# A change to a kernel

A Trainium2 kernel in Tile for eight cores. Each change is traced through the code before it is run; then its result is given, and at the end why.

## The inputs

From the reference program:

~~~python
D_MODEL = 2048
BATCH = 1
SEQ = 256
DEPTH = 1
D_MIX = D_MODEL
HEAD_DIM = 128
N_Q_HEADS = 8
N_KV_HEADS = 2
GROUP = N_Q_HEADS // N_KV_HEADS
ATTN_W = N_Q_HEADS * HEAD_DIM
LRU_W = D_MIX - ATTN_W
LRU_BLOCKS = 8
LRU_BW = LRU_W // LRU_BLOCKS
LRU_C = 8.0
CONV_W = 4
CONV_LEFT = 2
D_FF = 5632
PLE_DIM = 256
GRID_W = 64
ROPE_THETA = 10000.0
AXIS_DIM = HEAD_DIM // 2
Q_BLOCK = 128
EPS = 1e-6
IN_COLS = ATTN_W + 2 * N_KV_HEADS * HEAD_DIM + 2 * LRU_W
kernel_name = "hymba_style_bidir_attn_rglru_macaron_layer"
~~~

The reference program's inputs, by name, type and shape, before any split over the cores:

~~~text
x: bfloat16 [1, 256, 2048]
p: bfloat16 [1, 1, 256, 256]
norm_ffn1: bfloat16 [1, 2048]
w1_ffn1: bfloat16 [1, 2048, 5632]
w3_ffn1: bfloat16 [1, 2048, 5632]
w2_ffn1: bfloat16 [1, 5632, 2048]
norm_mix: bfloat16 [1, 2048]
w_in: bfloat16 [1, 2048, 3584]
q_norm: bfloat16 [1, 128]
k_norm: bfloat16 [1, 128]
conv_w: bfloat16 [1, 4, 1024]
conv_b: bfloat16 [1, 1024]
lru_wa: bfloat16 [1, 2, 8, 128, 128]
lru_ba: bfloat16 [1, 2, 8, 128]
lru_wi: bfloat16 [1, 2, 8, 128, 128]
lru_bi: bfloat16 [1, 2, 8, 128]
lru_lambda: bfloat16 [1, 2, 1024]
w_out: bfloat16 [1, 2048, 2048]
norm_ffn2: bfloat16 [1, 2048]
w1_ffn2: bfloat16 [1, 2048, 5632]
w3_ffn2: bfloat16 [1, 2048, 5632]
w2_ffn2: bfloat16 [1, 5632, 2048]
norm_ple: bfloat16 [1, 2048]
w_ple_gate: bfloat16 [1, 2048, 2048]
w_ple_proj: bfloat16 [1, 256, 2048]
norm_final: bfloat16 [2048]
~~~

## The kernel

This version passes the check below. Parts that the changes do not touch are left out, as marked.

~~~python
import math
import numpy as np
import concourse.bass as bass
from concourse import mybir
BF = mybir.dt.bfloat16
F16 = mybir.dt.float16
F32 = mybir.dt.float32
AF = mybir.ActivationFunctionType
OP = mybir.AluOpType
AX = mybir.AxisListType
A8 = ("core_a", "core_b", "hbm")
EPS = 1e-6
S = 2.0 ** -7
SM = 2.0 ** -4
def input_shard_spec():
    col = (None, None, A8)
    return {
        "w1_ffn1": col, "w3_ffn1": col, "w2_ffn1": (None, A8, None),
        "w1_ffn2": col, "w3_ffn2": col, "w2_ffn2": col,
        "w_out": col, "w_ple_gate": col, "w_ple_proj": col,
        "norm_mix": (None, A8), "norm_ffn1": (None, A8), "x": (None, None, A8), "norm_ffn2": (None, A8), "norm_ple": (None, A8),
        "norm_final": (A8,),
        "conv_w": col, "conv_b": (None, A8),
        "lru_wa": (None, None, A8, None, None), "lru_wi": (None, None, A8, None, None),
        "lru_ba": (None, None, A8, None), "lru_bi": (None, None, A8, None),
        "lru_lambda": col,
    }
def _rope_tables():
    tok = np.arange(256)
    inv = (10000.0 ** (-np.arange(0, 64, 2, dtype=np.float32) / 64)).astype(np.float32)
    ang = np.concatenate([(tok // 64)[:, None].astype(np.float32) * inv, (tok % 64)[:, None].astype(np.float32) * inv], axis=1)
    c, s = np.cos(ang).astype(np.float32), np.sin(ang).astype(np.float32)
    cc = np.repeat(c, 2, axis=1)
    ss = np.stack([-s, s], axis=-1).reshape(256, 128)
    tab = np.stack([cc, ss], axis=1).reshape(2, 128, 2, 128).transpose(1, 0, 2, 3)
    return np.ascontiguousarray(tab)
XC = [(0, 2), (2, 2), (4, 2), (6, 2), (8, 2), (10, 2), (12, 4)]
def kernel(tc, ins, outs):
    nc = tc.nc
    out = outs[0]
    ins = {k: (v if isinstance(v, bass.AP) else v[tuple(slice(None) for _ in v.shape)]) for k, v in ins.items()}
    V, A, P, T = nc.vector, nc.scalar, nc.gpsimd, nc.tensor
    def dve(out_, a, s1, op0, s2=None, op1=None):
        if op1 is None:
            return V.tensor_scalar(out_, a, s1, None, op0)
        return V.tensor_scalar(out_, a, s1, s2, op0, op1)
    dep = mybir.DependencyInfo(mybir.DependencyClass.Sync, mybir.DependencyReason.DATA)
    def after(a, b):
        tc.add_manual_dep(a.ins, b.ins.name, dep, reason="pace")
    queue = []
    def ld(dst, src, pace=None, hold=None):
        d = nc.sync.dma_start(out=dst, in_=src)
        if pace and len(queue) >= pace:
            after(d, queue[-pace])
        if hold is not None:
            after(d, hold)
        queue.append(d)
        return d
    from contextlib import ExitStack
    with ExitStack() as es:
        wp = es.enter_context(tc.sbuf_pool(name="wp", bufs=1))
        ap = es.enter_context(tc.sbuf_pool(name="ap", bufs=1))
        tp = es.enter_context(tc.sbuf_pool(name="tp", bufs=2))
        fp = es.enter_context(tc.sbuf_pool(name="fp", bufs=10))
        pp = es.enter_context(tc.psum_pool(name="pp", bufs=8))
        es.enter_context(tc.manual_schedule(engines={mybir.EngineType.PE, mybir.EngineType.SP, mybir.EngineType.Pool}))
        def ps(shape=(128, 512), dt=F32):
            return pp.tile(list(shape), dt, name="ps", tag="ps")
        def sb(name, shape, dt=F32, tag=None):
            return ap.tile(list(shape), dt, name=name, tag=tag or name)
# ... lines 71 to 77 left out
        P.affine_select(out=idb[:], in_=idb[:], compare_op=OP.not_equal, fill=1.0, base=0, pattern=[[-1, 128]], channel_multiplier=1)
        vr0 = sb("vr0", (2, 128), BF)
        nc.scalar.dma_start(out=vr0[:], in_=ins["norm_ffn1"].rearrange("o (k p) -> (o k) p", p=128))
        def load_half(n, half, c, pace=None, hold=None, hold1=None):
            w1, w3 = ins[f"w1_ffn{n}"][0], ins[f"w3_ffn{n}"][0]
            lo, hi = (0, 384) if half == 0 else (384, 704)
            k0, nk = XC[c] if half == 0 else (4 * c, 4)
            W = hi - lo
            t = wp.tile([128, nk, 2, W], BF, name=f"wu{n}{half}{c}", tag=f"wu{half}{c}")
            for m, w in enumerate((w1, w3)):
                i, r0 = k0 // 8, k0 % 8
                src = w.rearrange("(r i p) f -> p i r f", i=2, p=128)[:, i, r0:r0 + nk, lo:hi]
                ld(t[:, :, m, :], src, pace, hold if m == 0 else hold1)
            return t
# ... lines 92 to 94 left out
        wi = sb("wi", (128, 2, 8, 448), BF)
# ... lines 96 to 99 left out
        onesb = sb("onesb", (128, 1), BF)
        V.memset(onesb[:], 1.0)
        mhalf = sb("mhalf", (128, 4))
        V.memset(mhalf[:], -0.5)
        ident = sb("ident", (128, 128))
        A.copy(ident[:], idb[:])
        idh = sb("idh", (128, 128), F16)
        A.copy(idh[:], idb[:])
        up = sb("up", (128, 260), F16)
# ... lines 109 to 111 left out
        G = [sb(f"G{b}", (128, 8, 256), F16) for b in range(6)]
        PM, PR = [G[0], G[1]], [G[2], G[3]]
        X1 = [sb(f"X1{i}", (128, 8, 256), F16) for i in range(2)]
        FO = [sb(f"FO{t}", (128, 8, 128)) for t in range(2)]
        S4 = [sb(f"S4{t}", (128, 8, 1)) for t in range(2)]
        MA, ML = (t[:].bitcast(F16) for t in FO)
        X2 = [t[:].bitcast(BF) for t in X1]
        X3 = [t[:].bitcast(BF) for t in X1]
        SS = [sb(f"SS{i}", (128, 8, 2)) for i in range(4)]
        KV = sb("KV", (128, 8, 64), F16)
        KM = sb("KM", (128, 8, 64), F16)
        shared = [t[:] for t in (*G, *X1, *SS, *FO, *S4, KV, KM)]
        with tc.collective(replica_groups=g8, shared_outs=shared, sems=28) as cc:
            semn = [0]
            def bcast(dst, src, **kw):
                s_ = cc.sems[semn[0]]
                semn[0] += 1
                kw = kw or dict(repeat="R p f -> S p R f")
                inc = cc.remote_dma_broadcast_einops(dst, src, remote_sem=s_, **kw)
                tr = cc.last_trigger
                cc.wait_inc(s_, inc, acquire=[dst])
                return tr
            lastms = [None]
            def rstd(ss_ap, name, n, mul=1.0):
                ms = sb(f"ms{name}", (128, n))
                dve(ms[:], ss_ap, 1.0 / 2048 / mul ** 2, OP.mult, EPS / mul ** 2, OP.add)
                rs = sb(f"rs{name}", (128, n))
                P.tensor_tensor(rs[:], ms[:], mhalf[:, 0:n], OP.pow)
                lastms[0] = ms
                return rs
            def rbcast(rs, name):
                pr_ = ps()
                for t in range(2):
                    T.matmul(pr_[:, t * 128:(t + 1) * 128], lhsT=rs[:, t:t + 1].to_broadcast([128, 128]), rhs=ident[:], start=True, stop=True, skip_group_check=True)
                R = sb(f"R{name}", (128, 256))
                A.copy(R[:], pr_[:, 0:256])
                return R
            def act(psa, psb, R, g, np_=128, dup=False):
                a1 = fp.tile([128, 256], F32, name="a1", tag="f")
                V.tensor_tensor(a1[0:np_], psa, R[0:np_], OP.mult)
                th = fp.tile([128, 256], F32, name="th", tag="f")
                A.activation(th[0:np_], a1[0:np_], AF.Tanh, scale=0.5)
                br = fp.tile([128, 256], F32, name="br", tag="f")
                V.scalar_tensor_tensor(br[0:np_], psb, 0.5 * S, R[0:np_], OP.mult, OP.mult)
                s1 = fp.tile([128, 256], F32, name="s1", tag="f")
                V.scalar_tensor_tensor(s1[0:np_], th[0:np_], 1.0, a1[0:np_], OP.add, OP.mult)
                op = V.tensor_tensor(g[0:np_], s1[0:np_], br[0:np_], OP.mult)
                if dup:
                    op = V.tensor_tensor(g[64:128], s1[0:np_], br[0:np_], OP.mult)
                return op
            def up1(pa, w, k0, ks, hk):
                for k in ks:
                    for j in range(3):
                        for m in range(2):
                            T.matmul(pa[j][:, m * 256:(m + 1) * 256], lhsT=w[:, k - k0, m, j * 128:(j + 1) * 128], rhs=hk[k],
                                     start=(k == 0 and m == 0), stop=(k == 15), skip_group_check=True)
            def up2(pb, w, k, j, hk):
                for m in range(2):
                    T.matmul(pb[:, m * 256:(m + 1) * 256], lhsT=w[:, k % 4, m, j * 128:(j + 1) * 128], rhs=hk[k],
                             start=(k == 0 and m == 0), stop=(k == 15), skip_group_check=True)
            def pack(wb, c):
                w_ = wp.tile([128, 4, 2, 64], BF, name="wt", tag=f"wt{c}")
                P.tensor_copy(w_[:], wb[c][:, :, :, 256:320])
                return w_
            def up3(pt, wt, c, hk):
                for k in range(4 * c, 4 * c + 4):
                    T.matmul(pt[:, 0:256], lhsT=wt[:, k % 4].rearrange("p m f -> p (m f)"), rhs=hk[k], start=(k == 0), stop=(k == 15), skip_group_check=True)
            lasttr = [None]
            lastsm = [None]
            def resid(i, pd, xprev, xprevg, xnew, mul, gmul, dst, dt, pss):
                m = tp.tile([128, 256], dt, name="xm", tag="xm")
                lasttr[0] = V.scalar_tensor_tensor(m[:], pd[:, 0:256], gmul[:, i:i + 1], xprevg[:, i, :], OP.mult, OP.add)
                bcast(dst[i][:], m[:])
                V.scalar_tensor_tensor(xnew[:, i, :], pd[:, 0:256], mul, xprev[:, i, :], OP.mult, OP.add)
                sq = tp.tile([128, 256], BF, name="sq", tag="sq")
                A.activation(sq[:], xnew[:, i, :], AF.Square)
                def fin():
                    for t in range(2):
                        T.matmul(pss[:, t * 4 + i:t * 4 + i + 1], lhsT=sq[:, t * 128:(t + 1) * 128], rhs=onesb[:], start=True, stop=True, skip_group_check=True)
                return fin
            def share(sm, ssd, nm):
                bcast(ssd[:], sm[:])
                if nm == "1":
                    ld_wo(2, None, lastsm[0])
                    ld_wo(3)
                sst = sb(f"sst{nm}", (128, 2))
                V.tensor_reduce(sst[:], ssd[:].rearrange("p r t -> p t r"), AX.X, OP.add)
                return sst
            def stat(pss, ssd, nm):
                sm = sb(f"sm{nm}", (128, 2))
                lastsm[0] = V.tensor_reduce(sm[:], pss[:, 0:8].rearrange("p (t i) -> p t i", i=4)[:, :, 0:2], AX.X, OP.add)
                return share(sm, ssd, nm)
            def warm(n):
                pw = ps()
                for _ in range(n):
                    T.matmul(pw[:, 0:256], lhsT=wrm[:, 0:128], rhs=wrm[:, 0:256], start=True, stop=True, skip_group_check=True)
# ... lines 208 to 214 left out
            def xsend(i):
                for t in range(2):
                    tp_ = T.transpose(px[:, i, t, :], xo[:, t, i * 128:(i + 1) * 128], idb[:])
                m = tp.tile([128, 256], F16, name="xm", tag="xm")
                dve(m[:], px[:, i].rearrange("p t f -> p (t f)"), vf[:, i:i + 1], OP.mult)
                bcast(X1[i][:], m[:])
                return tp_
# ... lines 222 to 229 left out
            for b in range(5):
                t = wp.tile([128, 2048], BF, name=f"wd1{b}", tag=f"wd{b}")
                ld(t[:], ins["w2_ffn1"][0, b * 128:(b + 1) * 128])
                wd1.append(t)
            t = wp.tile([64, 2048], BF, name="wd15", tag="wd5")
            ld(t[:], ins["w2_ffn1"][0, 640:704])
            wd1.append(t)
            sm0 = sb("sm0", (128, 2))
            for t in range(2):
                jk = tp.tile([128, 256], BF, name="jk", tag="sq")
                A.activation(jk[:], xo[:, t, :], AF.Square, accum_out=sm0[:, t:t + 1])
            warm(8)
            pa = [ps() for _ in range(3)]
            sst0 = share(sm0, SS[3], "0")
            for c in range(7):
                up1(pa, wu1a[c], XC[c][0], range(XC[c][0], sum(XC[c])), hk)
            vr = sb("vr", (24, 128), BF)
            nrow = [0]
            def vec(src, n):
                r = nrow[0]
                nc.gpsimd.dma_start(out=vr[r:r + n, :], in_=src)
                nrow[0] += n
                return r
# ... lines 253 to 260 left out
            NV = nrow[0]
            xT = sb("xT", (128, 2, 256))
            A.copy(xT[:], px[:].rearrange("p i t f -> p i (t f)"))
            rs0 = rstd(sst0[:], "0", 2, 1.0 / S)
            R0 = rbcast(rs0, "0")
            g1 = [sb(f"g1{b}", (128, 256), F16) for b in range(6)]
            for j in range(3):
                act(pa[j][:, 0:256], pa[j][:, 256:512], R0, g1[j][:])
# ... lines 269 to 283 left out
                    vv = sb("vv", (128, NV))
# ... lines 285 to 288 left out
            def ld_in(i, n_, pace=None, hold=None):
                lo, n, off = offs[n_]
                ld(wi[:, i, :, lo:lo + n], win[:, i, :, bass.ds(off, n)], pace, hold)
            def ld_kv(i, pace, hold=None):
                for g in range(2):
                    ld(wi[:, i, :, 128 + 32 * g:160 + 32 * g], win[:, i, :, bass.ds(koff + 128 * g, 32)], pace, hold)
# ... lines 295 to 304 left out
            def ld_wo(c, pace=None, hold=None):
                ld(wo[:, c * 4:(c + 1) * 4, :], ins["w_out"][0, c * 512:(c + 1) * 512].rearrange("(k p) d -> p k d", p=128), pace, hold)
# ... lines 307 to 309 left out
            gm = sb("gm", (128, 3, 2))
            dve(gm[:, 0, :], vv[:, r_mix:r_mix + 2], 0.5, OP.mult)
            dve(gm[:, 1, :], vv[:, r_f2:r_f2 + 2], 1.0 / SM, OP.mult)
            dve(gm[:, 2, :], vv[:, r_ple:r_ple + 2], 0.5 / S, OP.mult)
            xTg = sb("xTg", (128, 2, 256))
            for i in range(2):
                dve(xTg[:, i, :], xT[:, i, :], vv[:, r_mix + i:r_mix + i + 1], OP.mult, S, OP.mult)
# ... lines 317 to 327 left out
            cp = sb("cp", (128, 2))
            dve(cp[:], sp[:], -4.0, OP.mult)
            cn = sb("cn", (128, 2))
            dve(cn[:], sp[:], 4.0, OP.mult)
            hb = sb("hb", (128, 4))
# ... lines 333 to 335 left out
            def rsum(i):
                psm = ps()
                for r in range(8):
                    T.matmul(psm[:, 0:256], lhsT=idh[:], rhs=PR[i][:, r, :], start=(r == 0), stop=(r == 7), skip_group_check=True)
                if not pss1:
                    pss1.append(ps())
                return resid(i, psm, xT, xTg, x1, 0.5 / S, gm[:, 0, :], X1, F16, pss1[0])
            def evac(i, q, lo, n, eng):
                dst = PM[i][:, 2 * q:2 * q + 2, :].rearrange("p r f -> p (r f)")[:, lo:lo + n]
                if eng:
                    return V.tensor_copy(dst, pd[q][:, lo:lo + n])
                return A.copy(dst, pd[q][:, lo:lo + n])
            trs_ = []
            for i in range(2):
                pd = [ps() for _ in range(4 + i)]
                def dmm(b, r, st):
                    K = 128 if b < 5 else 64
                    d = 2 * r + i
                    q, lo = (4, 0) if (i == 1 and r == 7) else (r // 2, (r % 2) * 256)
                    T.matmul(pd[q][:, lo:lo + 256], lhsT=wd1[b][0:K, d * 128:(d + 1) * 128], rhs=g1[b][0:K],
                             start=(b == 0 and lo == 0), stop=(b == 5), skip_group_check=True)
# ... lines 357 to 389 left out
            TC = sb("TC", (128, 2, 2, 128))
            TS = sb("TS", (128, 2, 2, 128))
            for t in range(2):
                for m in range(2):
                    after(V.tensor_tensor(TC[:, t, m, :], tabs[:, t, 0, :], gq[:, m, :], OP.mult), trs_[0])
                    gsw = gq[:, m, :].rearrange("p (a b) -> p a b", b=2)[:, :, ::-1]
                    after(V.tensor_tensor(TS[:, t, m, :].rearrange("p (a b) -> p a b", b=2), tabs[:, t, 1, :].rearrange("p (a b) -> p a b", b=2), gsw, OP.mult), trs_[0])
            pq, pu, py = ps(), ps(), ps()
            def proj(i, what):
                for r in range(8):
                    kw = dict(stop=(i == 1 and r == 7), skip_group_check=True)
                    st = i == 0 and r == 0
                    if what == "u":
                        T.matmul(pu[:, 0:256], lhsT=wi[:, i, r, 192:320], rhs=X1[i][:, r, :], start=st, **kw)
                    elif what == "y":
                        T.matmul(py[:, 0:256], lhsT=wi[:, i, r, 320:448], rhs=X1[i][:, r, :], start=st, **kw)
                    else:
                        t = int(what)
                        T.matmul(pq[:, t * 256:t * 256 + 192], lhsT=X1[i][:, r, t * 128:(t + 1) * 128], rhs=wi[:, i, r, 0:192], start=(st and t == 0), **kw)
            warm(10)
            proj(0, "0")
            proj(0, "1")
            fin1 = rsum(1)
            proj(0, "u")
            fin0()
            fin1()
            sst1 = stat(pss1[0], SS[0], "1")
            proj(0, "y")
            warm(4)
            proj(1, "0")
            proj(1, "1")
            es2 = ExitStack()
            es2.enter_context(tc.manual_schedule(engines={mybir.EngineType.Activation, mybir.EngineType.DVE}))
            pqv = pq[:].rearrange("p (t f) -> p t f", t=2)
            rs1 = rstd(sst1[:], "1", 2, 1.0 / S)
            ms1 = lastms[0]
            R1 = rbcast(rs1, "1")
            for g in range(2):
                src = pqv[:, :, 128 + 32 * g:160 + 32 * g].unsqueeze(1).to_broadcast([128, 4, 2, 32])
                cKM = V.tensor_copy(KM[:, 4 * g:4 * g + 4, :].rearrange("p s (t f) -> p s t f", t=2), src)
            trKV = bcast(KV[:], KM[:], rearrange="R p S f -> S p R f")
            KVt = KV[:].rearrange("p r (t f) -> p t r f", t=2)
            wu2a = [load_half(2, 0, c, 4, cKM if c == 0 else None) for c in range(4)]
            gf = sb("gf", (128, 256), BF)
            ld(gf[:], ins["norm_final"].unsqueeze(0).to_broadcast([128, 256]), 4)
# ... lines 435 to 439 left out
            em = sb("em", (128, 2, 2))
            dve(em[:, 0, :], ms1[:], 128 * EPS, OP.mult)
            dve(em[:, 1, :], ms1[:], EPS, OP.mult)
            rv = sb("rv", (128, 2))
            dve(rv[:], rs1[:], SM, OP.mult)
            ssq = sb("ssq", (128, 4))
            def sums(m, src):
                for t in range(2):
                    jk2 = tp.tile([128, 128], BF, name="jk2", tag="jk2")
                    j_ = jk2[:] if m == 0 else jk2[:].rearrange("p (a b) -> p a b", b=32)
                    A.activation(j_, src(t), AF.Square, accum_out=ssq[:, m * 2 + t:m * 2 + t + 1])
            def rmsq(m):
                mq = sb(f"mq{m}", (128, 2))
                V.scalar_tensor_tensor(mq[:], ssq[:, 2 * m:2 * m + 2], 1.0 if m == 0 else 1.0 / 128, em[:, m, :], OP.mult, OP.add)
                rq = sb(f"rq{m}", (128, 2))
                P.tensor_tensor(rq[:], mq[:], mhalf[:, 0:2], OP.pow)
                return rq
            def un(v):
                return v.rearrange("p t (a b) -> p t a b", b=2)
            def sw(v):
                return un(v)[:, :, :, ::-1]
            t1 = sb("t1", (128, 2, 2, 128), F32, "tabs")
            t2 = sb("t2", (128, 2, 2, 128))
            qr = sb("qr", (128, 2, 2, 128), F16)
            sums(0, lambda t: pqv[:, t, 0:128])
            proj(1, "u")
            V.tensor_tensor(up[:, 2:258], pu[:, 0:256], R1[:], OP.mult)
            es_ = rmsq(0)
            V.tensor_tensor(t1[:, 0], pqv[:, :, 0:128], TC[:, :, 0, :], OP.mult)
            puc = ps()
            for j in range(4):
                T.matmul(puc[:, 0:256], lhsT=dcw[:, j, :], rhs=up[:, j:j + 256], start=(j == 0), stop=(j == 3), skip_group_check=True)
            uh = sb("uh", (128, 256), F16)
            dve(uh[:], puc[:, 0:256], vv[:, r_cb:r_cb + 1], OP.add)
            sums(1, lambda t: KVt[:, t, 0:4, :])
            rnk = rmsq(1)
            V.tensor_tensor(un(t2[:, 0]), sw(pqv[:, :, 0:128]), un(TS[:, :, 0, :]), OP.mult)
            V.tensor_tensor(qr[:, 0], t1[:, 0], t2[:, 0], OP.add)
            trs = sb("trs", (128, 2, 2, 256), F32)
            at = sb("at", (128, 2, 256), F32)
            tz = sb("tz", (128, 2, 256), F32)
            a2 = sb("a2", (128, 2, 256), F32)
            ptr = [ps((128, 256), F16) for _ in range(2)]
            qT = sb("qT", (128, 2, 256), F16)
# ... lines 484 to 487 left out
            proj(1, "y")
            for t in range(2):
                T.transpose(ptr[0][:, t * 128:(t + 1) * 128], qr[:, 0, t, :], idh[:])
            for d in range(2):
                A.activation(trs[:, 0, d], pz[0][:, d * 256:(d + 1) * 256], AF.Tanh, bias=hb[:, d:d + 1], scale=0.5)
            kn = sb("kn", (128, 2, 128), F32)
            for t in range(2):
                dve(kn[:, t, :].rearrange("p (r f) -> p r f", f=32), KVt[:, t, 0:4, :], rnk[:, t:t + 1], OP.mult)
            P.tensor_tensor(t1[:, 1], kn[:], TC[:, :, 1, :], OP.mult)
            x1g = sb("x1g", (128, 2, 256))
            V.tensor_tensor(un(t2[:, 1]), sw(kn[:]), un(TS[:, :, 1, :]), OP.mult)
            V.tensor_copy(qT[:, 0, :], ptr[0][:])
            yy = fp.tile([128, 256], F32, name="yy", tag="f")
            V.tensor_tensor(yy[:], py[:, 0:256], R1[:], OP.mult)
            V.tensor_tensor(qr[:, 1], t1[:, 1], t2[:, 1], OP.add)
            c0 = math.sqrt(2.0 / math.pi)
            yt = fp.tile([128, 256], F32, name="yt", tag="f")
            V.scalar_tensor_tensor(yt[:], yy[:], 0.044715 * c0, yy[:], OP.mult, OP.mult)
            for t in range(2):
                T.transpose(ptr[1][:, t * 128:(t + 1) * 128], qr[:, 1, t, :], idh[:])
            V.tensor_copy(qT[:, 1, :], ptr[1][:])
            yi = fp.tile([128, 256], F32, name="yi", tag="f")
            V.scalar_tensor_tensor(yi[:], yt[:], c0, yy[:], OP.add, OP.mult)
            for d in range(2):
                A.activation(at[:, d], trs[:, 0, d], AF.Exp, bias=cp[:, d:d + 1], scale=cp[:, d:d + 1])
                A.activation(tz[:, d], trs[:, 0, d], AF.Tanh, bias=cn[:, d:d + 1], scale=cn[:, d:d + 1])
            for d in range(2):
                A.activation(trs[:, 1, d], pz[1][:, d * 256:(d + 1) * 256], AF.Tanh, bias=hb[:, 2 + d:3 + d], scale=0.5)
            ty = fp.tile([128, 256], F32, name="ty", tag="f")
            A.activation(ty[:], yi[:], AF.Tanh)
            psc = ps()
            for t in range(2):
                T.matmul(psc[:, t * 256:(t + 1) * 256], lhsT=qT[:, 0, t * 128:(t + 1) * 128], rhs=qT[:, 1, :], start=True, stop=True, skip_group_check=True)
            warm(10)
            mx = sb("mx", (128, 2))
            nm = sb("nm", (128, 2))
            for t in range(2):
                V.tensor_reduce(mx[:, t:t + 1], psc[:, t * 256:(t + 1) * 256], AX.X, OP.max)
                V.scalar_tensor_tensor(nm[:, t:t + 1], mx[:, t:t + 1], -1.0, es_[:, t:t + 1], OP.mult, OP.mult)
            pe = sb("pe", (128, 2, 256), F16)
            sme = sb("sme", (128, 2))
            for t in range(2):
                A.activation(pe[:, t, :], psc[:, t * 256:(t + 1) * 256], AF.Exp, bias=nm[:, t:t + 1], scale=es_[:, t:t + 1], accum_out=sme[:, t:t + 1])
            gy = fp.tile([128, 256], F32, name="gy", tag="f")
            V.scalar_tensor_tensor(gy[:], ty[:], 1.0, yy[:], OP.add, OP.mult)
            iu, hh = [fp.tile([128, 256], F32, name=f"iu{d}", tag="f") for d in range(2)], []
            for d in range(2):
                P.tensor_tensor(a2[:, d], at[:, d], at[:, d], OP.mult)
            P.tensor_tensor(iu[0][:], trs[:, 1, 0], uh[:], OP.mult)
            P.tensor_tensor(iu[0][:], iu[0][:], uh[:], OP.add)
            for i in range(2):
                P.tensor_scalar(x1g[:, i, :], x1[:, i, :], vv[:, r_f2 + i:r_f2 + i + 1], None, OP.mult)
            for d in range(2):
                V.scalar_tensor_tensor(a2[:, d], a2[:, d], 1.0, tz[:, d], OP.add, OP.mult)
            V.scalar_tensor_tensor(iu[1][:], trs[:, 1, 1], 1.0, uh[:], OP.add, OP.mult)
            mm = sb("mm", (128, 2, 256), F32)
            A.activation(mm[:], a2[:], AF.Sqrt)
            ri = sb("ri", (128, 2))
            V.reciprocal(ri[:], sme[:])
            dgr = sb("dgr", (128, 2, 128), F16)
            for t in range(2):
                dve(dgr[:, t, :], idh[:], ri[:, t:t + 1], OP.mult)
            ppT = ps()
            for t in range(2):
                for s_ in range(2):
                    T.matmul(ppT[:, s_ * 256 + t * 128:s_ * 256 + (t + 1) * 128], lhsT=pe[:, t, s_ * 128:(s_ + 1) * 128], rhs=dgr[:, t, :], start=True, stop=True, skip_group_check=True)
            vs = sb("vs", (128, 2, 128), F16)
            for t in range(2):
                dve(vs[:, t, :].rearrange("p (r f) -> p r f", f=32), KVt[:, t, 4:8, :], rv[:, t:t + 1], OP.mult)
            prT = sb("prT", (128, 2, 256), F16)
            A.copy(prT[:].rearrange("p s f -> p (s f)"), ppT[:])
            pav = ps()
            for s_ in range(2):
                T.matmul(pav[:, 0:256], lhsT=vs[:, s_, :], rhs=prT[:, s_, :], start=(s_ == 0), stop=(s_ == 1))
            ma = sb("ma", (128, 256), F16)
            A.copy(ma[:], pav[:, 0:256])
            bcast(MA, ma[:])
            def scan(d):
                b_ = fp.tile([128, 256], F32, name=f"bx{d}", tag="f")
                V.tensor_tensor(b_[:], iu[d][:], mm[:, d], OP.mult)
                h_ = fp.tile([128, 256], F32, name=f"hh{d}", tag="f")
                if d == 0:
                    V.tensor_tensor_scan(h_[:], at[:, d], b_[:], 0.0, OP.mult, OP.add)
                else:
                    V.tensor_tensor_scan(h_[:, ::-1], at[:, d, ::-1], b_[:, ::-1], 0.0, OP.mult, OP.add)
                hh.append(h_)
            scan(0)
            scan(1)
            hsum = fp.tile([128, 256], F32, name="hsum", tag="f")
# ... lines 577 to 580 left out
            es2.close()
# ... lines 582 to 592 left out
            wd2 = [wp.tile([128, 8, 256], BF, name=f"wd2{b}", tag=f"wd{b}") for b in range(5)] + [wp.tile([128, 4, 256], BF, name="wd25", tag="wd5")]
            wr = ins["w2_ffn2"][0].rearrange("(r f) d -> f r d", r=8)
            wtl = ins["w2_ffn2"][0].rearrange("(a two f) d -> two f a d", two=2, f=704)
            def ld_wd2(b, pace=None, hold=None):
                if b < 5:
                    return ld(wd2[b][:], wr[b * 128:(b + 1) * 128], pace, hold)
                for h_ in range(2):
                    ld(wd2[5][h_ * 64:(h_ + 1) * 64], wtl[h_, 640:704], pace)
# ... lines 601 to 605 left out
            pre = tp.tile([128, 1], F32, name="pre", tag="s4")
# ... lines 607 to 617 left out
            x2g = sb("x2g", (128, 2, 256), F32, "x1g")
            for i in range(2):
                A.activation(x2g[:, i, :], x2[:, i, :], AF.Identity, scale=vv[:, r_ple + i:r_ple + i + 1])
            def gsend(psa, psb, b, np_=128):
                g = sb(f"g2{b}", (128, 256), BF, f"g1{b}")
                op = act(psa, psb, R2, g[:], np_, np_ < 128)
                bcast(gd[b], g[:])
                return op
# ... lines 626 to 670 left out
            def gate(i, t):
                for r in range(8):
                    T.matmul(pgt[t][:, 0:256], lhsT=X3[i][:, r, t * 128:(t + 1) * 128], rhs=wg[:, i, r, :],
                             start=(i == 0 and r == 0), stop=(i == 1 and r == 7), skip_group_check=True)
# ... lines 675 to 687 left out
            rh = rstd(sst3[:], "3", 2, 0.5)
            fob = sb("fob", (128, 2, 8, 256), BF, "wo")
            for t in range(2):
                tg = fp.tile([128, 256], F32, name="tg", tag="f")
                A.activation(tg[:], pgt[t][:, 0:256], AF.Tanh, scale=rh[:, t:t + 1])
                x4 = fp.tile([128, 256], F32, name="x4", tag="f")
                V.tensor_tensor(x4[:], tg[:], hpp[:, t, :], OP.mult)
                V.tensor_tensor(x4[:], x4[:], xpp[:, t, :], OP.add)
                fm = tp.tile([128, 256], BF, name="fm", tag="fm")
                s4l = tp.tile([128, 1], F32, name="s4l", tag="s4l")
                jk3 = tp.tile([128, 256], BF, name="jk3", tag="sq")
# ... lines 699 to 702 left out
            for t in range(2):
                s4 = tp.tile([128, 1], F32, name="s4", tag="s4")
                V.tensor_reduce(s4[:], S4[t][:].rearrange("p r o -> p (r o)"), AX.X, OP.add)
                rs4 = rstd(s4[:], f"4{t}", 1)
                fo = fob[:, t]
                F = FO[t][:].bitcast(BF)
# ... lines 709 to 712 left out
~~~

## The check

Each version is built for the chip and then run in the instruction-level simulator with its race detector on. The run must end, and the outputs must be finite and agree with the reference within bounds. A version can fail by a data race, a semaphore race, a deadlock, NaN or inf, wrong values, a read of memory that it has not written, or a refusal by the build. The simulator fills memory that was never written with NaN and refuses most reads of bytes that still belong to an earlier tile. Tile gives a tile its slot at its first write; tiles of one tag take their slots in the order in which the code first writes them, while other ready work may be reordered; a deadlock over slots is found when the kernel is built.

## Change 1, to the kernel above

~~~diff
--- before.py
+++ after.py
@@ -12,6 +12,7 @@
 EPS = 1e-6
 S = 2.0 ** -7
 SM = 2.0 ** -4
+RC = math.sqrt(2048.0)
 def input_shard_spec():
     col = (None, None, A8)
     return {
@@ -99,6 +100,8 @@
         V.memset(ones[:], 1.0)
         onesb = sb("onesb", (128, 1), BF)
         V.memset(onesb[:], 1.0)
+        phalf = sb("phalf", (128, 1))
+        V.memset(phalf[:], 0.5)
         mhalf = sb("mhalf", (128, 4))
         V.memset(mhalf[:], -0.5)
         ident = sb("ident", (128, 128))
@@ -131,20 +134,16 @@
                 tr = cc.last_trigger
                 cc.wait_inc(s_, inc, acquire=[dst])
                 return tr
-            lastms = [None]
-            def rstd(ss_ap, name, n, mul=1.0):
-                ms = sb(f"ms{name}", (128, n))
-                dve(ms[:], ss_ap, 1.0 / 2048 / mul ** 2, OP.mult, EPS / mul ** 2, OP.add)
+            def rstd(ss_ap, name, n):
                 rs = sb(f"rs{name}", (128, n))
-                P.tensor_tensor(rs[:], ms[:], mhalf[:, 0:n], OP.pow)
-                lastms[0] = ms
+                P.tensor_tensor(rs[:], ss_ap, mhalf[:, 0:n], OP.pow)
                 return rs
-            def rbcast(rs, name):
+            def rbcast(rs, name, mul=1.0):
                 pr_ = ps()
                 for t in range(2):
                     T.matmul(pr_[:, t * 128:(t + 1) * 128], lhsT=rs[:, t:t + 1].to_broadcast([128, 128]), rhs=ident[:], start=True, stop=True, skip_group_check=True)
                 R = sb(f"R{name}", (128, 256))
-                A.copy(R[:], pr_[:, 0:256])
+                A.activation(R[:], pr_[:, 0:256], AF.Identity, scale=RC * mul)
                 return R
             def act(psa, psb, R, g, np_=128, dup=False):
                 a1 = fp.tile([128, 256], F32, name="a1", tag="f")
@@ -199,7 +198,8 @@
                 return sst
             def stat(pss, ssd, nm):
                 sm = sb(f"sm{nm}", (128, 2))
-                lastsm[0] = V.tensor_reduce(sm[:], pss[:, 0:8].rearrange("p (t i) -> p t i", i=4)[:, :, 0:2], AX.X, OP.add)
+                pi = pss[:, 0:8].rearrange("p (t i) -> p i t", i=4)
+                lastsm[0] = V.scalar_tensor_tensor(sm[:], pi[:, 1, :], 256 * EPS, pi[:, 0, :], OP.add, OP.add)
                 return share(sm, ssd, nm)
             def warm(n):
                 pw = ps()
@@ -240,7 +240,9 @@
                 A.activation(jk[:], xo[:, t, :], AF.Square, accum_out=sm0[:, t:t + 1])
             warm(8)
             pa = [ps() for _ in range(3)]
-            sst0 = share(sm0, SS[3], "0")
+            sm0e = sb("sm0e", (128, 2))
+            dve(sm0e[:], sm0[:], 256 * EPS, OP.add)
+            sst0 = share(sm0e, SS[3], "0")
             for c in range(7):
                 up1(pa, wu1a[c], XC[c][0], range(XC[c][0], sum(XC[c])), hk)
             vr = sb("vr", (24, 128), BF)
@@ -261,8 +263,8 @@
             NV = nrow[0]
             xT = sb("xT", (128, 2, 256))
             A.copy(xT[:], px[:].rearrange("p i t f -> p i (t f)"))
-            rs0 = rstd(sst0[:], "0", 2, 1.0 / S)
-            R0 = rbcast(rs0, "0")
+            rs0 = rstd(sst0[:], "0", 2)
+            R0 = rbcast(rs0, "0", 1.0 / S)
             g1 = [sb(f"g1{b}", (128, 256), F16) for b in range(6)]
             for j in range(3):
                 act(pa[j][:, 0:256], pa[j][:, 256:512], R0, g1[j][:])
@@ -310,7 +312,9 @@
             gm = sb("gm", (128, 3, 2))
             dve(gm[:, 0, :], vv[:, r_mix:r_mix + 2], 0.5, OP.mult)
             dve(gm[:, 1, :], vv[:, r_f2:r_f2 + 2], 1.0 / SM, OP.mult)
-            dve(gm[:, 2, :], vv[:, r_ple:r_ple + 2], 0.5 / S, OP.mult)
+            dve(gm[:, 2, :], vv[:, r_ple:r_ple + 2], 0.25 / S * RC, OP.mult)
+            vple = sb("vple", (128, 2))
+            dve(vple[:], vv[:, r_ple:r_ple + 2], 0.5 * RC, OP.mult)
             xTg = sb("xTg", (128, 2, 256))
             for i in range(2):
                 dve(xTg[:, i, :], xT[:, i, :], vv[:, r_mix + i:r_mix + i + 1], OP.mult, S, OP.mult)
@@ -394,9 +398,9 @@
                     after(V.tensor_tensor(TC[:, t, m, :], tabs[:, t, 0, :], gq[:, m, :], OP.mult), trs_[0])
                     gsw = gq[:, m, :].rearrange("p (a b) -> p a b", b=2)[:, :, ::-1]
                     after(V.tensor_tensor(TS[:, t, m, :].rearrange("p (a b) -> p a b", b=2), tabs[:, t, 1, :].rearrange("p (a b) -> p a b", b=2), gsw, OP.mult), trs_[0])
-            pq, pu, py = ps(), ps(), ps()
-            def proj(i, what):
-                for r in range(8):
+            pq, pu, py, pkv = ps(), ps(), ps(), ps((128, 2, 64))
+            def proj(i, what, rr=range(8)):
+                for r in rr:
                     kw = dict(stop=(i == 1 and r == 7), skip_group_check=True)
                     st = i == 0 and r == 0
                     if what == "u":
@@ -404,44 +408,48 @@
                     elif what == "y":
                         T.matmul(py[:, 0:256], lhsT=wi[:, i, r, 320:448], rhs=X1[i][:, r, :], start=st, **kw)
                     else:
-                        t = int(what)
-                        T.matmul(pq[:, t * 256:t * 256 + 192], lhsT=X1[i][:, r, t * 128:(t + 1) * 128], rhs=wi[:, i, r, 0:192], start=(st and t == 0), **kw)
+                        for t in range(2):
+                            if what == "q":
+                                T.matmul(pq[:, t * 256:t * 256 + 128], lhsT=X1[i][:, r, t * 128:(t + 1) * 128], rhs=wi[:, i, r, 0:128], start=(st and t == 0), **kw)
+                            else:
+                                T.matmul(pkv[:, t, :], lhsT=X1[i][:, r, t * 128:(t + 1) * 128], rhs=wi[:, i, r, 128:192], start=(st and t == 0), **kw)
             warm(10)
-            proj(0, "0")
-            proj(0, "1")
+            proj(0, "q")
             fin1 = rsum(1)
+            proj(0, "kv")
             proj(0, "u")
             fin0()
             fin1()
             sst1 = stat(pss1[0], SS[0], "1")
             proj(0, "y")
-            warm(4)
-            proj(1, "0")
-            proj(1, "1")
+            warm(3)
             es2 = ExitStack()
             es2.enter_context(tc.manual_schedule(engines={mybir.EngineType.Activation, mybir.EngineType.DVE}))
+            proj(1, "kv")
+            rs1 = rstd(sst1[:], "1", 2)
+            R1 = rbcast(rs1, "1", 1.0 / S)
+            for g in range(2):
+                src = pkv[:, :, 32 * g:32 + 32 * g].unsqueeze(1).to_broadcast([128, 4, 2, 32])
+                cKM = V.tensor_copy(KM[:, 4 * g:4 * g + 4, :].rearrange("p s (t f) -> p s t f", t=2), src)
+            bcast(KV[:], KM[:], rearrange="R p S f -> S p R f")
+            proj(1, "u")
             pqv = pq[:].rearrange("p (t f) -> p t f", t=2)
-            rs1 = rstd(sst1[:], "1", 2, 1.0 / S)
-            ms1 = lastms[0]
-            R1 = rbcast(rs1, "1")
-            for g in range(2):
-                src = pqv[:, :, 128 + 32 * g:160 + 32 * g].unsqueeze(1).to_broadcast([128, 4, 2, 32])
-                cKM = V.tensor_copy(KM[:, 4 * g:4 * g + 4, :].rearrange("p s (t f) -> p s t f", t=2), src)
-            trKV = bcast(KV[:], KM[:], rearrange="R p S f -> S p R f")
             KVt = KV[:].rearrange("p r (t f) -> p t r f", t=2)
             wu2a = [load_half(2, 0, c, 4, cKM if c == 0 else None) for c in range(4)]
-            gf = sb("gf", (128, 256), BF)
-            ld(gf[:], ins["norm_final"].unsqueeze(0).to_broadcast([128, 256]), 4)
+            gf0 = sb("gf0", (128, 256), BF)
+            ld(gf0[:], ins["norm_final"].unsqueeze(0).to_broadcast([128, 256]), 4)
             pin = sb("pin", (128, 2, 256), BF)
             ld(pin[:], ins["p"][0, 0].rearrange("(t p) d -> p t d", p=128), 4)
             wpp = sb("wpp", (128, 2, 256), BF)
             ld(wpp[:], ins["w_ple_proj"][0].rearrange("(k p) d -> p k d", p=128), 4)
             wu2a += [load_half(2, 0, c, 4) for c in range(4, 7)]
+            V.tensor_tensor(up[:, 2:258], pu[:, 0:256], R1[:], OP.mult)
             em = sb("em", (128, 2, 2))
-            dve(em[:, 0, :], ms1[:], 128 * EPS, OP.mult)
-            dve(em[:, 1, :], ms1[:], EPS, OP.mult)
+            dve(em[:, 0, :], sst1[:], 128 * EPS * S * S / 2048, OP.mult)
+            dve(em[:, 1, :], sst1[:], EPS * S * S / 2048, OP.mult)
             rv = sb("rv", (128, 2))
-            dve(rv[:], rs1[:], SM, OP.mult)
+            dve(rv[:], rs1[:], SM * RC / S, OP.mult)
+            proj(1, "q")
             ssq = sb("ssq", (128, 4))
             def sums(m, src):
                 for t in range(2):
@@ -460,124 +468,133 @@
                 return un(v)[:, :, :, ::-1]
             t1 = sb("t1", (128, 2, 2, 128), F32, "tabs")
             t2 = sb("t2", (128, 2, 2, 128))
-            qr = sb("qr", (128, 2, 2, 128), F16)
-            sums(0, lambda t: pqv[:, t, 0:128])
-            proj(1, "u")
-            V.tensor_tensor(up[:, 2:258], pu[:, 0:256], R1[:], OP.mult)
-            es_ = rmsq(0)
-            V.tensor_tensor(t1[:, 0], pqv[:, :, 0:128], TC[:, :, 0, :], OP.mult)
+            qr0 = sb("qr0", (128, 2, 128), F16)
+            qr1 = sb("qr1", (128, 2, 128), F16)
             puc = ps()
             for j in range(4):
                 T.matmul(puc[:, 0:256], lhsT=dcw[:, j, :], rhs=up[:, j:j + 256], start=(j == 0), stop=(j == 3), skip_group_check=True)
+            kraw = sb("kraw", (128, 2, 128), F16)
+            A.copy(kraw[:].rearrange("p t (r f) -> p t r f", f=32), KVt[:, :, 0:4, :])
+            t1k = sb("t1k", (128, 2, 128))
+            P.tensor_tensor(t1k[:], kraw[:], TC[:, :, 1, :], OP.mult)
+            V.tensor_tensor(un(t2[:, 1]), sw(kraw[:]), un(TS[:, :, 1, :]), OP.mult)
+            sums(1, lambda t: kraw[:, t, :].rearrange("p (a b) -> p a b", b=32))
             uh = sb("uh", (128, 256), F16)
-            dve(uh[:], puc[:, 0:256], vv[:, r_cb:r_cb + 1], OP.add)
-            sums(1, lambda t: KVt[:, t, 0:4, :])
+            A.activation(uh[:], puc[:, 0:256], AF.Identity, bias=vv[:, r_cb:r_cb + 1])
+            proj(1, "y", range(4))
+            V.tensor_tensor(t1[:, 0], pqv[:, :, 0:128], TC[:, :, 0, :], OP.mult)
             rnk = rmsq(1)
             V.tensor_tensor(un(t2[:, 0]), sw(pqv[:, :, 0:128]), un(TS[:, :, 0, :]), OP.mult)
-            V.tensor_tensor(qr[:, 0], t1[:, 0], t2[:, 0], OP.add)
+            V.tensor_tensor(qr1[:], t1k[:], t2[:, 1], OP.add)
+            V.tensor_tensor(qr0[:], t1[:, 0], t2[:, 0], OP.add)
             trs = sb("trs", (128, 2, 2, 256), F32)
             at = sb("at", (128, 2, 256), F32)
             tz = sb("tz", (128, 2, 256), F32)
             a2 = sb("a2", (128, 2, 256), F32)
-            ptr = [ps((128, 256), F16) for _ in range(2)]
-            qT = sb("qT", (128, 2, 256), F16)
             pz = [ps(), ps()]
             for m in range(2):
                 for d in range(2):
                     T.matmul(pz[m][:, d * 256:(d + 1) * 256], lhsT=lw[:, m, d, :], rhs=uh[:], start=True, stop=True, skip_group_check=True)
-            proj(1, "y")
-            for t in range(2):
-                T.transpose(ptr[0][:, t * 128:(t + 1) * 128], qr[:, 0, t, :], idh[:])
+            proj(1, "y", range(4, 8))
+            ptq, ptk = ps((128, 256), F16), ps()
+            for t in range(2):
+                T.transpose(ptq[:, t * 128:(t + 1) * 128], qr0[:, t, :], idh[:])
             for d in range(2):
                 A.activation(trs[:, 0, d], pz[0][:, d * 256:(d + 1) * 256], AF.Tanh, bias=hb[:, d:d + 1], scale=0.5)
-            kn = sb("kn", (128, 2, 128), F32)
-            for t in range(2):
-                dve(kn[:, t, :].rearrange("p (r f) -> p r f", f=32), KVt[:, t, 0:4, :], rnk[:, t:t + 1], OP.mult)
-            P.tensor_tensor(t1[:, 1], kn[:], TC[:, :, 1, :], OP.mult)
-            x1g = sb("x1g", (128, 2, 256))
-            V.tensor_tensor(un(t2[:, 1]), sw(kn[:]), un(TS[:, :, 1, :]), OP.mult)
-            V.tensor_copy(qT[:, 0, :], ptr[0][:])
+            dgk = sb("dgk", (128, 2, 128), F16)
+            for t in range(2):
+                dve(dgk[:, t, :], idh[:], rnk[:, t:t + 1], OP.mult)
+            for t in range(2):
+                T.matmul(ptk[:, t * 128:(t + 1) * 128], lhsT=qr1[:, t, :], rhs=dgk[:, t, :], start=True, stop=True, skip_group_check=True)
+            qT = sb("qT", (128, 256), F16)
+            V.tensor_copy(qT[:], ptq[:])
+            kT = sb("kT", (128, 256), F16)
+            V.tensor_copy(kT[:], ptk[:, 0:256])
+            psc = [ps(), ps()]
+            for t in range(2):
+                T.matmul(psc[t][:, 0:256], lhsT=qT[:, t * 128:(t + 1) * 128], rhs=kT[:], start=True, stop=True, skip_group_check=True)
+            warm(6)
+            def expo(d):
+                A.activation(at[:, d], trs[:, 0, d], AF.Exp, bias=cp[:, d:d + 1], scale=cp[:, d:d + 1])
+                A.activation(tz[:, d], trs[:, 0, d], AF.Tanh, bias=cn[:, d:d + 1], scale=cn[:, d:d + 1])
+            expo(0)
+            expo(1)
+            sums(0, lambda t: pqv[:, t, 0:128])
+            es_ = rmsq(0)
             yy = fp.tile([128, 256], F32, name="yy", tag="f")
             V.tensor_tensor(yy[:], py[:, 0:256], R1[:], OP.mult)
-            V.tensor_tensor(qr[:, 1], t1[:, 1], t2[:, 1], OP.add)
+            mx = sb("mx", (128, 2))
+            nm = sb("nm", (128, 2))
+            for t in range(2):
+                V.tensor_reduce(mx[:, t:t + 1], psc[t][:, 0:256], AX.X, OP.max)
+                V.scalar_tensor_tensor(nm[:, t:t + 1], mx[:, t:t + 1], -1.0, es_[:, t:t + 1], OP.mult, OP.mult)
+            for d in range(2):
+                A.activation(trs[:, 1, d], pz[1][:, d * 256:(d + 1) * 256], AF.Tanh, bias=hb[:, 2 + d:3 + d], scale=0.5)
+            sqa = sb("sqa", (128, 2, 256))
+            mmt = [sb(f"mm{d}", (128, 256)) for d in range(2)]
+            for d in range(2):
+                P.tensor_tensor(sqa[:, d], at[:, d], at[:, d], OP.mult)
+            for d in range(2):
+                V.scalar_tensor_tensor(a2[:, d], sqa[:, d], 1.0, tz[:, d], OP.add, OP.mult)
+                P.tensor_tensor(mmt[d][:], a2[:, d], phalf[:, 0:1].to_broadcast([128, 256]), OP.pow)
             c0 = math.sqrt(2.0 / math.pi)
             yt = fp.tile([128, 256], F32, name="yt", tag="f")
             V.scalar_tensor_tensor(yt[:], yy[:], 0.044715 * c0, yy[:], OP.mult, OP.mult)
-            for t in range(2):
-                T.transpose(ptr[1][:, t * 128:(t + 1) * 128], qr[:, 1, t, :], idh[:])
-            V.tensor_copy(qT[:, 1, :], ptr[1][:])
             yi = fp.tile([128, 256], F32, name="yi", tag="f")
             V.scalar_tensor_tensor(yi[:], yt[:], c0, yy[:], OP.add, OP.mult)
-            for d in range(2):
-                A.activation(at[:, d], trs[:, 0, d], AF.Exp, bias=cp[:, d:d + 1], scale=cp[:, d:d + 1])
-                A.activation(tz[:, d], trs[:, 0, d], AF.Tanh, bias=cn[:, d:d + 1], scale=cn[:, d:d + 1])
-            for d in range(2):
-                A.activation(trs[:, 1, d], pz[1][:, d * 256:(d + 1) * 256], AF.Tanh, bias=hb[:, 2 + d:3 + d], scale=0.5)
+            vs = sb("vs", (128, 2, 128), F16)
+            for t in range(2):
+                dve(vs[:, t, :].rearrange("p (r f) -> p r f", f=32), KVt[:, t, 4:8, :], rv[:, t:t + 1], OP.mult)
+            pe = [sb(f"pe{t}", (128, 256), F16) for t in range(2)]
+            sme = [sb(f"sme{t}", (128, 1)) for t in range(2)]
+            iu = [fp.tile([128, 256], F32, name=f"iu{d}", tag="f") for d in range(2)]
+            hh = []
+            for t in range(2):
+                A.activation(pe[t][:], psc[t][:, 0:256], AF.Exp, bias=nm[:, t:t + 1], scale=es_[:, t:t + 1], accum_out=sme[t][:])
             ty = fp.tile([128, 256], F32, name="ty", tag="f")
             A.activation(ty[:], yi[:], AF.Tanh)
-            psc = ps()
-            for t in range(2):
-                T.matmul(psc[:, t * 256:(t + 1) * 256], lhsT=qT[:, 0, t * 128:(t + 1) * 128], rhs=qT[:, 1, :], start=True, stop=True, skip_group_check=True)
-            warm(10)
-            mx = sb("mx", (128, 2))
-            nm = sb("nm", (128, 2))
-            for t in range(2):
-                V.tensor_reduce(mx[:, t:t + 1], psc[:, t * 256:(t + 1) * 256], AX.X, OP.max)
-                V.scalar_tensor_tensor(nm[:, t:t + 1], mx[:, t:t + 1], -1.0, es_[:, t:t + 1], OP.mult, OP.mult)
-            pe = sb("pe", (128, 2, 256), F16)
-            sme = sb("sme", (128, 2))
-            for t in range(2):
-                A.activation(pe[:, t, :], psc[:, t * 256:(t + 1) * 256], AF.Exp, bias=nm[:, t:t + 1], scale=es_[:, t:t + 1], accum_out=sme[:, t:t + 1])
-            gy = fp.tile([128, 256], F32, name="gy", tag="f")
-            V.scalar_tensor_tensor(gy[:], ty[:], 1.0, yy[:], OP.add, OP.mult)
-            iu, hh = [fp.tile([128, 256], F32, name=f"iu{d}", tag="f") for d in range(2)], []
             for d in range(2):
-                P.tensor_tensor(a2[:, d], at[:, d], at[:, d], OP.mult)
-            P.tensor_tensor(iu[0][:], trs[:, 1, 0], uh[:], OP.mult)
-            P.tensor_tensor(iu[0][:], iu[0][:], uh[:], OP.add)
-            for i in range(2):
-                P.tensor_scalar(x1g[:, i, :], x1[:, i, :], vv[:, r_f2 + i:r_f2 + i + 1], None, OP.mult)
-            for d in range(2):
-                V.scalar_tensor_tensor(a2[:, d], a2[:, d], 1.0, tz[:, d], OP.add, OP.mult)
-            V.scalar_tensor_tensor(iu[1][:], trs[:, 1, 1], 1.0, uh[:], OP.add, OP.mult)
-            mm = sb("mm", (128, 2, 256), F32)
-            A.activation(mm[:], a2[:], AF.Sqrt)
-            ri = sb("ri", (128, 2))
-            V.reciprocal(ri[:], sme[:])
-            dgr = sb("dgr", (128, 2, 128), F16)
-            for t in range(2):
-                dve(dgr[:, t, :], idh[:], ri[:, t:t + 1], OP.mult)
-            ppT = ps()
-            for t in range(2):
+                V.scalar_tensor_tensor(iu[d][:], trs[:, 1, d], 1.0, uh[:], OP.add, OP.mult)
+            ppT = [ps(), ps()]
+            prT = [sb(f"prT{t}", (128, 2, 128), F16) for t in range(2)]
+            def norm(t):
+                ri = sb(f"ri{t}", (128, 1))
+                V.reciprocal(ri[:], sme[t][:])
+                dgr = sb(f"dgr{t}", (128, 128), F16)
+                dve(dgr[:], idh[:], ri[:], OP.mult)
                 for s_ in range(2):
-                    T.matmul(ppT[:, s_ * 256 + t * 128:s_ * 256 + (t + 1) * 128], lhsT=pe[:, t, s_ * 128:(s_ + 1) * 128], rhs=dgr[:, t, :], start=True, stop=True, skip_group_check=True)
-            vs = sb("vs", (128, 2, 128), F16)
-            for t in range(2):
-                dve(vs[:, t, :].rearrange("p (r f) -> p r f", f=32), KVt[:, t, 4:8, :], rv[:, t:t + 1], OP.mult)
-            prT = sb("prT", (128, 2, 256), F16)
-            A.copy(prT[:].rearrange("p s f -> p (s f)"), ppT[:])
-            pav = ps()
-            for s_ in range(2):
-                T.matmul(pav[:, 0:256], lhsT=vs[:, s_, :], rhs=prT[:, s_, :], start=(s_ == 0), stop=(s_ == 1))
-            ma = sb("ma", (128, 256), F16)
-            A.copy(ma[:], pav[:, 0:256])
-            bcast(MA, ma[:])
+                    T.matmul(ppT[t][:, s_ * 128:(s_ + 1) * 128], lhsT=pe[t][:, s_ * 128:(s_ + 1) * 128], rhs=dgr[:], start=True, stop=True, skip_group_check=True)
+                A.copy(prT[t][:].rearrange("p s f -> p (s f)"), ppT[t][:, 0:256])
             def scan(d):
                 b_ = fp.tile([128, 256], F32, name=f"bx{d}", tag="f")
-                V.tensor_tensor(b_[:], iu[d][:], mm[:, d], OP.mult)
+                V.tensor_tensor(b_[:], iu[d][:], mmt[d][:], OP.mult)
                 h_ = fp.tile([128, 256], F32, name=f"hh{d}", tag="f")
                 if d == 0:
                     V.tensor_tensor_scan(h_[:], at[:, d], b_[:], 0.0, OP.mult, OP.add)
                 else:
                     V.tensor_tensor_scan(h_[:, ::-1], at[:, d, ::-1], b_[:, ::-1], 0.0, OP.mult, OP.add)
                 hh.append(h_)
+            norm(0)
+            norm(1)
+            pav = ps()
+            for t in range(2):
+                for s_ in range(2):
+                    T.matmul(pav[:, t * 128:(t + 1) * 128], lhsT=vs[:, s_, :], rhs=prT[t][:, s_, :], start=(s_ == 0 and t == 0), stop=(s_ == 1), skip_group_check=True)
+            ma = sb("ma", (128, 256), F16)
+            A.copy(ma[:], pav[:, 0:256])
+            bcast(MA, ma[:])
             scan(0)
+            gy = fp.tile([128, 256], F32, name="gy", tag="f")
+            V.scalar_tensor_tensor(gy[:], ty[:], 1.0, yy[:], OP.add, OP.mult)
             scan(1)
             hsum = fp.tile([128, 256], F32, name="hsum", tag="f")
             V.tensor_tensor(hsum[:], hh[0][:], hh[1][:], OP.add)
             ml = sb("ml", (128, 256), F16)
             mlop = V.scalar_tensor_tensor(ml[:], hsum[:], 0.25 * SM, gy[:], OP.mult, OP.mult)
             bcast(ML, ml[:])
+            x1g = sb("x1g", (128, 2, 256))
+            for i in range(2):
+                A.activation(x1g[:, i, :], x1[:, i, :], AF.Identity, scale=vv[:, r_f2 + i:r_f2 + i + 1])
             es2.close()
             warm(16)
             po = [ps(), ps()]
@@ -616,8 +633,10 @@
                     R2 = rbcast(rs2, "2")
             wt2 = [pack(wu2b, c) for c in range(4)]
             x2g = sb("x2g", (128, 2, 256), F32, "x1g")
+            gf = sb("gf", (128, 256))
+            A.activation(gf[:], gf0[:], AF.Identity, scale=RC)
             for i in range(2):
-                A.activation(x2g[:, i, :], x2[:, i, :], AF.Identity, scale=vv[:, r_ple + i:r_ple + i + 1])
+                A.activation(x2g[:, i, :], x2[:, i, :], AF.Identity, scale=vple[:, i:i + 1])
             def gsend(psa, psb, b, np_=128):
                 g = sb(f"g2{b}", (128, 256), BF, f"g1{b}")
                 op = act(psa, psb, R2, g[:], np_, np_ < 128)
@@ -685,7 +704,7 @@
                 V.tensor_tensor(xpp[:, t, :], px3[:, 0:256], hpp[:, t, :], OP.add)
             gate(1, 0)
             gate(1, 1)
-            rh = rstd(sst3[:], "3", 2, 0.5)
+            rh = rstd(sst3[:], "3", 2)
             fob = sb("fob", (128, 2, 8, 256), BF, "wo")
             for t in range(2):
                 tg = fp.tile([128, 256], F32, name="tg", tag="f")
@@ -703,7 +722,9 @@
             for t in range(2):
                 s4 = tp.tile([128, 1], F32, name="s4", tag="s4")
                 V.tensor_reduce(s4[:], S4[t][:].rearrange("p r o -> p (r o)"), AX.X, OP.add)
-                rs4 = rstd(s4[:], f"4{t}", 1)
+                s4e = tp.tile([128, 1], F32, name="s4e", tag="s4e")
+                dve(s4e[:], s4[:], 2048 * EPS, OP.add)
+                rs4 = rstd(s4e[:], f"4{t}", 1)
                 fo = fob[:, t]
                 F = FO[t][:].bitcast(BF)
                 dve(fo[:, 0:6, :], F[:, 0:6, :], rs4[:, 0:1], OP.mult)
~~~

### Trace

1. Hunks in order.
   - `RC = math.sqrt(2048.0)` and the one-column tile `phalf` (0.5) are added.
   - `rstd` becomes a bare `pow` on Pool. `rbcast` scales by `RC * mul` on ScalarE.
   - `stat` replaces a `tensor_reduce` over PSUM with a `scalar_tensor_tensor` on two views of `pss`.
   - `sm0e`, `vple` and `gm[:, 2, :]` carry the new constants.
   - `proj` is split into "q" and "kv", and K/V gets its own bank, `pkv`.
   - `em` and `rv` are rebuilt from `sst1` and `rs1`.
   - The attention block is reordered, with `kraw`, `t1k`, `dgk`, `ptq`, `ptk`, `psc[t]`, `pe[t]` and `ppT[t]`. The square root becomes a Pool `pow`.
   - `x1g` moves to ScalarE. `gf0`/`gf`, `rh` and `s4e` change.

2. Does the epsilon survive? Each of eight cores adds `256 * EPS`, so `sst` is sum + 2048·EPS. `rs` is then 1/(RC·sqrt(mean+EPS)), and `RC * mul` in `rbcast` restores the old R. For `em`, the old `ms1` was (mean+EPS)·S². The new `sst1 * S * S / 2048` is the same number. For `rv`, `SM * RC / S` restores the old 1/S factor. All three agree.

3. Does the third norm balance? The old `rh` held 0.5/sqrt(mean+EPS), and the new one lacks 0.5·RC. `gm[:, 2]` goes from 0.5/S to 0.25·RC/S, a ratio of 0.5·RC, and `vple` has 0.5·RC. Both terms of that `resid` rise equally, and X3 is a BF view, so range is not at risk. For the last norm, `s4e` adds 2048·EPS and `gf` carries RC. The use of `gf` lies in left-out lines.

4. Is the new projection accumulation sound? In `pkv`, trip i=0, r=0, t=0 has start set and clears the bank's bits. Then t=1 writes columns 64–127 with clear bits and overwrites; r=1 adds to both. The last trip, i=1, r=7, only sets stop. `pq` does the same at columns 0–127 and 256–383. "y" as `range(4)` then `range(4, 8)` still covers r=0..7, with stop at r=7. In `pav`, start falls only on t=0, s_=0; t=1, s_=0 finds clear bits at columns 128–255.

5. Operand legality in `stat`. `pi = pss[:, 0:8].rearrange("p (t i) -> p i t", i=4)` is a view of the tile passed as `pss1[0]`, made by `pss1.append(ps())` in the PSUM pool. The layout is right: `pi[:, 1, :]` is columns 1 and 5, `pi[:, 0, :]` columns 0 and 4, all written by `fin0` and `fin1`. But `V.scalar_tensor_tensor(sm[:], pi[:, 1, :], 256 * EPS, pi[:, 0, :], OP.add, OP.add)` takes both tensor inputs from PSUM. The scalar is an immediate, so this is not the pointer-scalar exemption. The Trainium skill's page "PSUM — Partial Sum Buffer" allows a VectorE instruction at most one tensor input from PSUM, and states that the second is read as zeros with no error reported.

6. What follows from that? `sm` becomes columns 1 and 5 plus 256·EPS, so the i=0 half of each core's squares is missing. The sum over cores is then about half, and `rs1` about 1.41 times too big. It feeds `R1`, `em` and `rv`, so the u, y and v paths are scaled by about 1.41. The q and k norms divide out their own scale, but v does not. The values stay finite. The removed `tensor_reduce` had only one PSUM input, so the old code was free of this. Later uses of `stat`, if left-out lines call it for "2" and "3", would err the same way.

7. Do the other new VectorE operands have the same problem? `t1[:, 0]` takes PSUM `pqv` with SBUF `TC`; `t2[:, 0]` likewise takes SBUF `TS`. `up` takes `pu` with `R1`, and `nm` reads `mx` and `es_` in SBUF. Pool reads `kraw`, `at`, `a2` and `phalf`, none of them in PSUM. These are legal.

8. Can the PSUM slots lock? Around `psc[1]` the live tiles are at most `pq`, `py`, `pz[0]`, `pz[1]`, `psc[0]` and `psc[1]`: six of eight. The next `warm` needs a seventh. `ptq` is freed by `V.tensor_copy(qT[:], ptq[:])`, which waits for transposes already issued and stands behind the `dgk` writes in DVE order. `kT` needs `dgk`, then `rnk`, then `sums(1)`, all earlier in ScalarE, DVE and Pool order. No cycle shows.

9. Is delayed K normalisation equal? `lhsT=qr1`, `rhs=dgk` gives the K transpose with each token column multiplied by `rnk`. RoPE acts within one token, so scaling afterwards is equivalent. `dgk` is fp16, and an `rnk` of order 100 fits.

10. Could the Pool square root give NaN? `a2` is (a²+1)·tanh(cn·(1+trs)), with trs ≥ −1 and `cn` positive if `sp` is a softplus. The base is non-negative.

11. Tags and moved reads. `x1g` is written before `es2.close()`, and `x2g` takes its slot later. In tag "f", twelve tiles from `yy` to `hsum` pass through ten slots. `hh1`, the eleventh, needs one of the earlier ten freed, such as `yt`, whose last reader `yi` is earlier in DVE order. `KVt` is read after the `wait_inc` on `KV`. The SBUF growth is a few KiB, and the total cannot be formed. Whether a left-out line still names `trKV` or `lastms` cannot be seen.

12. Weighing. The only break in the printed lines is the double PSUM read in `stat`, certain on every schedule if the rule is modelled. A builder refusal of that operand pair is possible, but the rule as stated raises no error, so a finite mis-scaling is more likely. A simulator that reads both operands would let the version pass. The forecast is wrong values, with a pass as the main alternative.

Verdict before the run: it gives wrong values (chance of passing: 36 in 100).

### Result

The version was refused by the build.

~~~text
AssertionError: scalar_tensor_tensor: in0 and in1 cannot both be in PSUM; an instruction reads at most one non-scalar input from PSUM (copy one to SBUF first)
~~~

## Trying a fix

Step 5 found this fault: the refused `in0` and `in1` are `pi[:, 1, :]` and `pi[:, 0, :]` in `stat`. A repair can add the columns through one PSUM operand and keep `256 * EPS`; other printed VectorE calls take at most one.

~~~diff
--- before.py
+++ after.py
@@ -199,6 +199,7 @@
             def stat(pss, ssd, nm):
                 sm = sb(f"sm{nm}", (128, 2))
-                pi = pss[:, 0:8].rearrange("p (t i) -> p i t", i=4)
-                lastsm[0] = V.scalar_tensor_tensor(sm[:], pi[:, 1, :], 256 * EPS, pi[:, 0, :], OP.add, OP.add)
+                smr = sb(f"smr{nm}", (128, 2))
+                V.tensor_reduce(smr[:], pss[:, 0:8].rearrange("p (t i) -> p t i", i=4)[:, :, 0:2], AX.X, OP.add)
+                lastsm[0] = dve(sm[:], smr[:], 256 * EPS, OP.add)
                 return share(sm, ssd, nm)
             def warm(n):
~~~

`tensor_reduce` has a single PSUM input and sums the same two columns; `dve` then adds 256·EPS from SBUF, so `sst1` keeps its intended value. The new tile costs 8 bytes of data per partition for each call, plus padding. The remaining risk is a second fault in the reordered attention block, in the eight PSUM slots or in left-out lines using removed names; a pass is more likely. Chance of passing: 74 in 100.

The patched version was refused by the build.

~~~text
ValueError: Not enough space for pool "fp" with 10 kb per partition, max_allocated=0 in MemoryType.SB. There was 8.3125 kb per partition left
Pool allocated at kernel.py:65
~~~

### A second try, on top of the first

The first fault is gone: the build no longer refuses `stat`, and an SBUF overflow that it hid now shows. Pool `fp` is ten slots of 256 F32 values, 10 kb; 8.3125 kb was left, so 1.6875 kb is missing. Change 1 added `sqa` (2 kb), `t1k` (1 kb), `kraw` and `dgk` (0.5 kb each) and the F32 `gf` (1 kb) beside `gf0`, against 1 kb freed by `kn`; `smr` adds under 0.1 kb a call. Each has its own tag in `ap`, `bufs=1`, so dead tiles keep their space. A repair must free 1.6875 kb. `sqa` alone suffices: it has the size of `t2`, whose last readers, the adds into `qr1` and `qr0`, come before the squares in the code. Sharing that tag keeps every new operation.

~~~diff
--- before.py
+++ after.py
@@ -532,5 +532,5 @@
             for d in range(2):
                 A.activation(trs[:, 1, d], pz[1][:, d * 256:(d + 1) * 256], AF.Tanh, bias=hb[:, 2 + d:3 + d], scale=0.5)
-            sqa = sb("sqa", (128, 2, 256))
+            sqa = sb("sqa", (128, 2, 256), F32, "t2")
             mmt = [sb(f"mm{d}", (128, 256)) for d in range(2)]
             for d in range(2):
~~~

The shared tag frees 2 kb, so 10.3125 kb is left for the 10 kb of `fp`. The first square on Pool now also waits for the two adds that read `t2`; they come earlier in DVE order and need no later Pool result, so no cycle forms. The margin is 0.3125 kb, and a pool in left-out lines could exceed it. The numerics and PSUM slots are still unrun; a pass remains more likely. Chance of passing: 77 in 100.

The patched version passed the check.

The run confirms that both patches together build and pass; the patched version was not run on a chip. They cure both faults. The cost is part of the change: `stat` again uses a `tensor_reduce`, now followed by a separate addition, and the first square on Pool must wait for the last readers of `t2`. `t1[:, 1]` stands unused and could hold `t1k`, but its 1 kb would not be enough alone.

## Why change 1 failed

The rule is that a VectorE instruction may take at most one tensor input from PSUM. The build enforces it, and the Trainium skill's PSUM page states the same limit. The old `V.tensor_reduce` had one input, which protected these lines.

The second fault is one of space. Tiles with tags of their own in a pool with `bufs=1` add up whether or not their lifetimes overlap, and the other pools, here `fp`, must fit in what is left. Before the change the squares were written in place into `a2`, so no tile `sqa` was needed.

On a chip. The build refuses this version, so no program exists and nothing reaches a chip.

The trace in hindsight. Step 5 found the right line and rule. Step 6 then computed a halved sum, which no run shows, and step 12 chose wrong values. Step 6 also says that `rs1` feeds `em`, but the new `em` lines read `sst1`; `rs1` feeds `R1` and `rv`. The false assumption was that a rule described as reporting no error on the chip is probably unguarded by the builder too. The check lists a refusal by the build as a failure of its own, and a version that the build refuses computes no value.

Step 8's count around `psc[1]` stops at the next `warm` and does not follow `ppT` and `pav`, which need slots later. Its finding of no cycle is borne out, since the patched version changes no PSUM allocation and builds. Step 11 saw growth of a few KiB in SBUF but drew no failure from it, and step 12 called the double PSUM read the only break in the printed lines. The space fault was a second one. The total could not be formed from the printed lines, but growth of about 4 kb from `sqa`, `t1k`, `kraw`, `dgk` and `gf`, less `kn`, could be, and it deserved to be weighed as a risk.

To carry over. When a change writes a VectorE instruction with two tensor inputs, trace both to their pool; two from PSUM is refused by the build, even though the chip is described as giving no error. When a change adds tiles with tags of their own, sum their bytes and treat the growth as a risk even where the total is unknown.
